# A change to a kernel

A Trainium2 kernel in Tile for eight cores. Each change is traced through the code before it is run; then its result is given, and at the end why.

## The inputs

From the reference program:

~~~python
D_MODEL = 2048
BATCH = 1
SEQ = 256
DEPTH = 1
ATTN_HEADS = 8
ATTN_HEAD_DIM = 128
MOBA_BLOCK = 256
MOBA_TOPK = 3
MOBA_Q_CHUNK = 64
REL_BUCKETS = 32
REL_MAX_DIST = 128
RET_HEADS = 8
RET_KEY_DIM = 128
RET_VAL_DIM = 256
RET_CHUNK = 128
ROPE_BASE = 10000.0
FFN_DIM = 5632
CONV_WIDTH = 3
EPS = 1e-6
ATTN_WIDTH = ATTN_HEADS * ATTN_HEAD_DIM
RET_QK_WIDTH = RET_HEADS * RET_KEY_DIM
RET_V_WIDTH = RET_HEADS * RET_VAL_DIM
IN_SPLITS = (ATTN_WIDTH, ATTN_WIDTH, ATTN_WIDTH, RET_QK_WIDTH, RET_QK_WIDTH,
             RET_V_WIDTH, RET_V_WIDTH, D_MODEL, D_MODEL)
IN_WIDTH = sum(IN_SPLITS)
N_MOD = 6
kernel_name = "hybrid_moba_retention_block"
_drawn_inputs = setup_float32
def setup_float32(seed: int = 0) -> dict:
    key = jax.random.key(0)
    ks = jax.random.split(key, 18)
    f32 = jnp.float32
    L = DEPTH
    def nrm(k, shape, scale):
        return jax.random.normal(k, shape, f32) * scale
    return {
        "x": nrm(ks[0], (BATCH, SEQ, D_MODEL), 1.0),
        "c": nrm(ks[1], (BATCH, D_MODEL), 1.0),
        "w_ada": nrm(ks[2], (L, D_MODEL, N_MOD * D_MODEL), D_MODEL ** -0.5),
        "b_ada": nrm(ks[3], (L, N_MOD * D_MODEL), 0.01),
        "norm1_g": 1.0 + nrm(ks[4], (L, D_MODEL), 0.02),
        "w_in": nrm(ks[5], (L, D_MODEL, IN_WIDTH), D_MODEL ** -0.5),
        "q_norm_g": 1.0 + nrm(ks[6], (L, ATTN_HEAD_DIM), 0.02),
        "k_norm_g": 1.0 + nrm(ks[7], (L, ATTN_HEAD_DIM), 0.02),
        "rel_bias": nrm(ks[8], (REL_BUCKETS, ATTN_HEADS), 0.3),
        "ret_norm_g": 1.0 + nrm(ks[9], (L, RET_V_WIDTH), 0.02),
        "w_attn_br": nrm(ks[10], (L, ATTN_WIDTH, D_MODEL), ATTN_WIDTH ** -0.5),
        "w_ret_br": nrm(ks[11], (L, RET_V_WIDTH, D_MODEL), RET_V_WIDTH ** -0.5),
        "w_o": nrm(ks[12], (L, D_MODEL, D_MODEL), D_MODEL ** -0.5),
        "norm2_g": 1.0 + nrm(ks[13], (L, D_MODEL), 0.02),
        "w_up": nrm(ks[14], (L, D_MODEL, 2 * FFN_DIM), D_MODEL ** -0.5),
        "conv_w": nrm(ks[15], (L, CONV_WIDTH, 2 * FFN_DIM), CONV_WIDTH ** -0.5),
        "conv_b": nrm(ks[16], (L, 2 * FFN_DIM), 0.01),
        "w_down": nrm(ks[17], (L, FFN_DIM, D_MODEL), FFN_DIM ** -0.5),
    }
def setup_float32(seed=0):
    import zlib
    import numpy as np
    out = dict(_drawn_inputs(seed))
    spreads = {}
    factors = {'b_ada': 3.424,
     'norm1_g': 5.321,
     'q_norm_g': 8.0,
     'k_norm_g': 8.0,
     'rel_bias': 10.779,
     'ret_norm_g': 8.0,
     'norm2_g': 14.28,
     'conv_b': 33.289}
    for name, (base, spread) in spreads.items():
        noise = np.random.default_rng([zlib.crc32(name.encode()), seed]).standard_normal(out[name].shape)
        drawn = base * np.exp(spread * noise) if base else spread * noise
        out[name] = __import__('jax').numpy.asarray(drawn.astype(out[name].dtype))
    for name, factor in factors.items():
        out[name] = (out[name] * factor).astype(out[name].dtype)
    return out
def setup_inputs():
    return {k: jnp.asarray(v).astype(jnp.bfloat16) for k, v in setup_float32(0).items()}
~~~

## The kernel

This version passes the check below.

~~~python
import math
import numpy as np
import ml_dtypes
import concourse.bass as bass
from concourse import mybir
BF = mybir.dt.bfloat16
F32 = mybir.dt.float32
ALU = mybir.AluOpType
ACT = mybir.ActivationFunctionType
AX = mybir.AxisListType
D = 2048
S = 256
KT = D // 128
FFN = 5632
FC = FFN // 8
EPS = 1e-6
GROUPS = [list(range(8))]
ALL8 = ("core_a", "core_b", "hbm")
def input_shard_spec():
    return {
        "x": (None, None, ALL8),
        "norm1_g": (None, ALL8),
        "norm2_g": (None, ALL8),
        "ret_norm_g": (None, ALL8),
        "rel_bias": (None, ALL8),
        "w_attn_br": (None, None, ALL8),
        "w_ret_br": (None, None, ALL8),
        "w_o": (None, None, ALL8),
        "w_down": (None, ALL8, None),
    }
def _bucket(n):
    n = np.maximum(np.asarray(n), 0)
    nf = np.maximum(n, 1).astype(np.float32)
    large = 16 + (np.log(nf / np.float32(16)) / np.float32(math.log(8.0)) * np.float32(16)).astype(np.int32)
    return np.where(n < 16, n, np.minimum(large, 31))
def _tables():
    onehot = np.zeros((33, 383), np.float32)
    for m in range(383):
        d = 255 - m
        if d >= 0:
            onehot[_bucket(d), m] = 1.0
        else:
            onehot[32, m] = 1.0
    half = 64
    freqs = np.power(np.float32(10000.0), -np.arange(half, dtype=np.float32) / half)
    ang = np.arange(S, dtype=np.float32)[None, :] * freqs[:, None]
    cos = np.concatenate([np.cos(ang), np.cos(ang)], 0)
    sin = np.concatenate([np.sin(ang), -np.sin(ang)], 0)
    rope = np.stack([cos, sin], 1)
    dec = np.zeros((8, 128, 256), np.float64)
    p = np.arange(128)[:, None]
    c = np.arange(256)[None, :]
    for h in range(8):
        g = 1.0 - 2.0 ** (-5.0 - h)
        dec[h] = np.where(c >= p, g ** np.maximum(c - p, 0), 0.0) * 128.0**-0.5
    eye = np.stack([np.eye(128), np.eye(128)[::-1]], 1)
    b = ml_dtypes.bfloat16
    return (onehot.astype(b), rope.astype(b), dec.astype(np.float32), eye.astype(b))
def kernel(tc, ins, outs):
    nc = tc.nc
    out = outs[0]
    onehot_np, rope_np, dec_np, eye_np = _tables()
    onehot_d = nc.inline_tensor(onehot_np, "onehot_tab")
    rope_d = nc.inline_tensor(rope_np, "rope_tab")
    dec_d = nc.inline_tensor(dec_np, "dec_tab")
    eye_d = nc.inline_tensor(eye_np, "eye_tab")
    ext_d = nc.dram_tensor("bias_ext", [1, 384], BF)
    V, A, T, G, SP = nc.vector, nc.scalar, nc.tensor, nc.gpsimd, nc.sync
    DI = mybir.DependencyInfo(mybir.DependencyClass.Sync, mybir.DependencyReason.DATA)
    pid = SP.partition_id()
    import contextlib
    with contextlib.ExitStack() as es:
        cst = es.enter_context(tc.sbuf_pool(name="cst", bufs=1))
        wp = es.enter_context(tc.sbuf_pool(name="wp", bufs=1))
        sb = es.enter_context(tc.sbuf_pool(name="sb", bufs=1))
        pa = es.enter_context(tc.psum_pool(name="pa", bufs=1))
        ssa = sb.tile([128, 8, 2], F32, name="ssa")
        hT8 = sb.tile([128, 8, 512], BF, name="hT8")
        eva = sb.tile([128, 8, 256], BF, name="eva")
        evr = sb.tile([128, 8, 512], BF, name="evr")
        ev3s = [sb.tile([128, 8, 256], BF, name=f"ev3_{h}") for h in range(2)]
        ev4 = sb.tile([128, 8, 2, 260], BF, name="ev4")
        cc = es.enter_context(tc.collective(
            replica_groups=GROUPS, shared_outs=[t[:] for t in (ssa, hT8, eva, evr, *ev3s, ev4)], sems=15))
        free_sems = list(cc.sems)
        es.enter_context(tc.manual_schedule())
        def psum(tag, dt=F32):
            bufs = {"acc": 5, "tr": 2, "mv": 1}[tag]
            return pa.tile([128, 2048 // (2 if dt == BF else 4)], dt, tag=tag, bufs=bufs, name=tag)
        def xchg(dst, src, **kw):
            sem = free_sems.pop(0)
            cc.remote_dma_broadcast_einops(dst, src, remote_sem=sem, **kw)
            cc.wait_inc(sem, 16, acquire=[dst])
        chain = []
        def wload1(dst, src, depth=3):
            d = SP.dma_start(out=dst, in_=src)
            if len(chain) >= depth:
                tc.add_manual_dep(d.ins, chain[-depth].ins.name, DI, reason="bounded queue")
            chain.append(d)
            return d
        def wload(dst, src, parts=2, depth=3, gate=None):
            n = dst.shape[1]
            for a in range(0, n, n // parts):
                d = wload1(dst[:, a:a + n // parts, :], src[:, a:a + n // parts, :], depth)
                if gate is not None:
                    tc.add_manual_dep(d.ins, gate.ins.name, DI, reason="exchange first")
                    gate = None
        w8 = lambda name, shape=(KT, 256): wp.tile([128, *shape], BF, tag="w8", bufs=8, name=name)
        kview = lambda ap: ap.rearrange("(k p) n -> p k n", p=128)
        win = ins["w_in"]
        wup = ins["w_up"]
        ada = {}
        def adaload(sec, **kw):
            ada[sec] = w8(f"ada{sec}")
            wload(ada[sec][:], kview(ins["w_ada"][0, :, bass.ds(pid * 256 + sec * 2048, 256)]), **kw)
        def winload(dst, col, n, **kw):
            wload(dst, kview(win[0, :, bass.ds(pid * n + col, n)]), **kw)
        rowsC = cst.tile([16, 128], BF, name="rowsC")
        rowsP = cst.tile([20, 128], BF, name="rowsP")
        rowsB = cst.tile([44, 128], BF, name="rowsB")
        xs = sb.tile([128, 2, 256], BF, name="xs")
        A.dma_start(out=xs[:], in_=ins["x"].rearrange("o (h p) n -> p (o h) n", p=128))
        eye = cst.tile([128, 2, 128], BF, name="eye")
        G.dma_start(out=eye[:], in_=eye_d[:, :, :])
        ident = eye[:, 0, :]
        anti = eye[:, 1, :]
        A.dma_start(out=rowsC[:], in_=ins["c"].rearrange("o (r p) -> (o r) p", p=128))
        mhalf = cst.tile([128, 4], F32, name="mhalf")
        V.memset(mhalf[:], -0.5)
        warm = cst.tile([128, 2], F32, name="warm")
        A.activation(warm[:], mhalf[:, 0:2], ACT.Tanh)
        for a, n, nm in ((12, 2, "norm1_g"), (14, 2, "norm2_g"), (16, 2, "ret_norm_g"), (18, 1, "q_norm_g"),
                         (19, 1, "k_norm_g")):
            A.dma_start(out=rowsP[a:a + n, :], in_=ins[nm].rearrange("o (r p) -> (o r) p", p=128))
        adaload(1)
        SP.dma_start(out=rowsP[0:12, :],
                     in_=ins["b_ada"].rearrange("o (s n) -> (o s) n", s=6)[:, bass.ds(pid * 256, 256)]
                     .rearrange("s (j p) -> s j p", p=128))
        adaload(0)
        relc = cst.tile([33, 1], BF, name="relc")
        V.memset(relc[32:33, :], -1.0e30)
        onehot = cst.tile([33, 383], BF, name="onehot")
        rope = cst.tile([128, 2, 256], BF, name="rope")
        dec = cst.tile([128, 256], F32, name="dec")
        acts = [sb.tile([128, 256], BF, name=f"act{i}") for i in range(6)]
        V.memset(acts[5][64:128, :], 0.0)
        onesb = cst.tile([128, 1], BF, name="onesb")
        V.memset(onesb[:], 1.0)
        onesf = cst.tile([128, 128], F32, name="onesf")
        V.memset(onesf[:], 1.0)
        ss0 = sb.tile([128, 2], F32, name="ss0")
        junk = sb.tile([128, 256], BF, name="junk")
        for h in range(2):
            V.scalar_tensor_tensor(junk[:], xs[:, h, :], 1.0, xs[:, h, :], ALU.mult, ALU.mult,
                                   accum_out=ss0[:, h:h + 1])
        xchg(ssa[:], ss0[:], repeat="R p f -> S p R f")
        G.dma_start(out=relc[0:32, :], in_=ins["rel_bias"][:, :])
        G.dma_start(out=onehot[:], in_=onehot_d[:, :])
        wsec = {}
        def secload(nm, col, **kw):
            wsec[nm] = w8("w" + nm)
            winload(wsec[nm][:], col, 256, **kw)
        secload("ga", 9216)
        pt = psum("tr", BF)
        T.transpose(pt[:, 0:16], rowsC[:], ident[0:16, 0:16])
        colC = cst.tile([128, 16], F32, name="colC")
        V.tensor_copy(colC[:], pt[:, 0:16])
        th = sb.tile([128, 16], F32, name="th")
        A.activation(th[:], colC[:], ACT.Tanh, scale=0.5)
        pxr = psum("tr", BF)
        for h in range(2):
            for j in range(2):
                T.transpose(pxr[:, j * 256 + h * 128:j * 256 + h * 128 + 128], xs[:, h, j * 128:(j + 1) * 128], ident)
        xT = sb.tile([128, 2, 256], BF, name="xT")
        V.tensor_copy(xT[:].rearrange("p a b -> p (a b)"), pxr[:, 0:512])
        sc = sb.tile([128, 16], F32, name="sc")
        V.scalar_tensor_tensor(sc[:], th[:], 1.0, colC[:], ALU.add, ALU.mult)
        csil = sb.tile([128, 16], BF, name="csil")
        V.tensor_scalar(csil[:], sc[:], 0.5, None, ALU.mult)
        mod = sb.tile([128, 6, 2], F32, name="mod")
        def modmm(sec):
            pm = psum("mv")
            for kk in range(0, KT, 8):
                for j in range(2):
                    for k in range(kk, kk + 8):
                        T.matmul(pm[:, j:j + 1], lhsT=ada[sec][:, k, j * 128:(j + 1) * 128], rhs=csil[:, k:k + 1],
                                 start=k == 0 and j == 0, stop=k == KT - 1 and j == 1)
            return pm
        def modadd(sec, pm):
            V.tensor_tensor(mod[:, sec, :], pm[:, 0:2], b_adac[:, sec, :], ALU.add)
        rs1 = sb.tile([128, 2], F32, name="rs1")
        V.tensor_reduce(rs1[:], ssa[:].rearrange("p r h -> p h r"), op=ALU.add, axis=AX.X)
        V.tensor_scalar(rs1[:], rs1[:], 1.0 / D, EPS, ALU.mult, ALU.add)
        rstd1 = sb.tile([128, 2], F32, name="rstd1")
        G.tensor_tensor(rstd1[:], rs1[:], mhalf[:, 0:2], ALU.pow)
        xn = sb.tile([128, 2, 256], BF, name="xn")
        for h in range(2):
            V.tensor_scalar(xn[:, h, :], xs[:, h, :], rstd1[:, h:h + 1], None, ALU.mult)
        pm1 = modmm(1)
        pt2 = psum("tr", BF)
        T.transpose(pt2[:, 0:20], rowsP[:], ident[0:20, 0:20])
        colA = cst.tile([128, 20], F32, name="colA")
        V.tensor_copy(colA[:], pt2[:, 0:20])
        b_adac = colA[:, 0:12].rearrange("p (s j) -> p s j", j=2)
        g1c, g2c, grc = colA[:, 12:14], colA[:, 14:16], colA[:, 16:18]
        modadd(1, pm1)
        A1 = sb.tile([128, 2], F32, name="A1")
        V.scalar_tensor_tensor(A1[:], mod[:, 1, :], 1.0, g1c, ALU.add, ALU.mult)
        pxn = psum("tr", BF)
        for h in range(2):
            for j in range(2):
                T.transpose(pxn[:, j * 256 + h * 128:j * 256 + h * 128 + 128], xn[:, h, j * 128:(j + 1) * 128], ident)
        pm0 = modmm(0)
        modadd(0, pm0)
        hown = sb.tile([128, 2, 256], BF, name="hown")
        for j in range(2):
            ho = V.tensor_scalar(hown[:, j, :], pxn[:, j * 256:(j + 1) * 256], A1[:, j:j + 1], mod[:, 0, j:j + 1],
                                 ALU.mult, ALU.add)
            xchg(hT8[:, :, j * 256:(j + 1) * 256], hown[:, j, :], repeat="R p f -> S p R f")
        hT = hT8[:].rearrange("p r (j t) -> p (r j) t", j=2)
        KO = list(range(0, KT, 2)) + list(range(1, KT, 2))
        pe = psum("mv")
        T.matmul(pe[0:1, 0:383], lhsT=relc[:], rhs=onehot[:], start=True, stop=True)
        extr = sb.tile([1, 384], BF, name="extr")
        V.tensor_copy(extr[:, 0:383], pe[0:1, 0:383])
        G.dma_start(out=rope[:], in_=rope_d[:, :, :])
        G.dma_start(out=ext_d[:, 0:383], in_=extr[:, 0:383])
        biasT = cst.tile([128, 256], BF, name="biasT")
        G.dma_start(out=biasT[:], in_=bass.AP(ext_d, 0, [[1, 128], [1, 256]]))
        wqk = w8("wqk")
        for i in range(2):
            winload(wqk[:, :, i * 128:(i + 1) * 128], 1024 * i, 128, gate=ho if i == 0 else None)
        wv = wp.tile([128, KT, 128], BF, name="wv")
        winload(wv[:], 2048, 128)
        cw = ins["conv_w"][0]
        for base, nt, src in ((0, 3, cw), (33, 1, ins["conv_b"])):
            for half in range(2):
                b0 = base + half * 5 * nt
                SP.dma_start(out=rowsB[b0:b0 + 5 * nt, :],
                             in_=src[:, bass.ds(pid * FC + half * FFN, 640)].rearrange("o (r p) -> o r p", p=128))
                SP.dma_start(out=rowsB[base + 10 * nt:base + 11 * nt, half * 64:half * 64 + 64],
                             in_=src[:, bass.ds(pid * FC + half * FFN + 640, 64)])
        SP.dma_start(out=dec[:], in_=dec_d[bass.ds(pid, 1), :, :].rearrange("o p c -> p (o c)"))
        wqk2 = w8("wqk2")
        for i in range(2):
            winload(wqk2[:, :, i * 128:(i + 1) * 128], 3072 + 1024 * i, 128)
        secload("vr", 5120)
        secload("gr", 7168, parts=4)
        secload("gb", 11264, parts=4)
        watt = wp.tile([128, 8, 256], BF, name="watt")
        wload(watt[:], kview(ins["w_attn_br"][0]), parts=2)
        wret = w8("wret")
        wload(wret[:], kview(ins["w_ret_br"][0]), parts=4)
        adaload(2, parts=4)
        wo = w8("wo")
        wload(wo[:], kview(ins["w_o"][0]), parts=4)
        adaload(4, parts=4)
        adaload(3, parts=4)
        up0 = []
        for half in range(2):
            t = w8(f"up0{half}")
            wload(t[:], kview(wup[0, :, bass.ds(pid * FC + half * FFN, 256)]), parts=4)
            up0.append(t)
        up1 = wp.tile([128, KT, 2, 448], BF, name="up1")
        for a in range(0, KT, 4):
            for half in range(2):
                wload1(up1[:, a:a + 4, half, :], kview(wup[0, :, bass.ds(pid * FC + half * FFN + 256, 448)])[:, a:a + 4, :])
        wd = []
        for kt in range(0, 6, 2):
            t = w8(f"wd{kt}", (2, D))
            for i in range(2):
                rows = 128 if kt + i < 5 else 64
                wload1(t[0:rows, i, :], ins["w_down"][0, (kt + i) * 128:(kt + i) * 128 + rows, :])
                wd.append(t[:, i, :])
        adaload(5)
        def proj_t(nm):
            p = psum("acc")
            for ks in (KO[:8], KO[8:]):
                for j in range(2):
                    for k in ks:
                        T.matmul(p[:, j * 256:(j + 1) * 256], lhsT=wsec[nm][:, k, j * 128:(j + 1) * 128],
                                 rhs=hT[:, k, :], start=k == 0 and j == 0, stop=k == KT - 1 and j == 1)
            return p
        def gate_tanh(nm):
            p = proj_t(nm)
            t = sb.tile([128, 2, 256], BF, name="t" + nm)
            A.activation(t[:].rearrange("p a b -> p (a b)"), p[:], ACT.Tanh, scale=0.5)
            return t
        tga = gate_tanh("ga")
        pqk = psum("acc")
        ss = sb.tile([128, 4], F32, name="ss")
        for h in range(2):
            for k in range(KT):
                T.matmul(pqk[:, h * 256:(h + 1) * 256], lhsT=hT[:, k, h * 128:(h + 1) * 128], rhs=wqk[:, k, :],
                         start=k == 0, stop=k == KT - 1)
            for qk in range(2):
                A.activation(junk[:, 0:128], pqk[:, h * 256 + qk * 128:h * 256 + qk * 128 + 128], ACT.Square,
                             accum_out=ss[:, h * 2 + qk:h * 2 + qk + 1])
        ssm = sb.tile([128, 4], F32, name="ssm")
        V.tensor_scalar(ssm[:], ss[:], 1.0 / 128, EPS, ALU.mult, ALU.add)
        rqk = sb.tile([128, 4], F32, name="rqk")
        G.tensor_tensor(rqk[:], ssm[:], mhalf[:], ALU.pow)
        qkn = sb.tile([128, 2, 2, 128], BF, name="qkn")
        for h in range(2):
            for qk in range(2):
                V.tensor_scalar(qkn[:, qk, h, :], pqk[:, h * 256 + qk * 128:h * 256 + qk * 128 + 128],
                                rqk[:, h * 2 + qk:h * 2 + qk + 1], None, ALU.mult)
        pva = psum("acc")
        for h in range(2):
            for k in range(KT):
                T.matmul(pva[:, h * 128:(h + 1) * 128], lhsT=hT[:, k, h * 128:(h + 1) * 128], rhs=wv[:, k, :],
                         start=k == 0, stop=k == KT - 1)
        vA = sb.tile([128, 2, 128], BF, name="vA")
        V.tensor_copy(vA[:].rearrange("p a b -> p (a b)"), pva[:, 0:256])
        pr = psum("acc")
        for qk in range(2):
            for k in range(KT):
                T.matmul(pr[:, qk * 256:(qk + 1) * 256], lhsT=wqk2[:, k, qk * 128:(qk + 1) * 128], rhs=hT[:, k, :],
                         start=k == 0, stop=k == KT - 1)
            if qk == 0:
                pq = psum("tr", BF)
                for i in range(2):
                    for h in range(2):
                        T.transpose(pq[:, i * 256 + h * 128:i * 256 + h * 128 + 128], qkn[:, i, h, :], ident)
        qT = sb.tile([128, 256], BF, name="qT")
        kTt = sb.tile([128, 256], BF, name="kTt")
        V.tensor_scalar(qT[:], pq[:, 0:256], colA[:, 18:19], None, ALU.mult)
        V.tensor_scalar(kTt[:], pq[:, 256:512], colA[:, 19:20], 128.0**-0.5, ALU.mult, ALU.mult)
        ps = psum("acc")
        s0, s1 = ps[:, 0:128], ps[:, 128:384]
        T.matmul(s0, lhsT=qT[:, 0:128], rhs=kTt[:, 0:128], start=True, stop=False)
        T.matmul(s0, lhsT=anti, rhs=biasT[:, 128:256], start=False, stop=True)
        T.matmul(s1, lhsT=qT[:, 128:256], rhs=kTt[:, :], start=True, stop=False)
        T.matmul(s1, lhsT=anti, rhs=biasT[:, 0:256], start=False, stop=True)
        nmx = sb.tile([128, 2], F32, name="nmx")
        sm = sb.tile([128, 2], F32, name="sm")
        pe_ = sb.tile([128, 384], F32, name="pexp")
        pn = sb.tile([128, 384], BF, name="pn")
        rsm = sb.tile([128, 2], F32, name="rsm")
        for h, (a, b) in enumerate(((0, 128), (128, 384))):
            V.tensor_reduce(nmx[:, h:h + 1], ps[:, a:b], op=ALU.max, axis=AX.X, negate=True)
            A.activation(pe_[:, a:b], ps[:, a:b], ACT.Exp, bias=nmx[:, h:h + 1], accum_out=sm[:, h:h + 1])
        qkr = sb.tile([128, 2, 256], BF, name="qkr")
        for qk in range(2):
            src = pr[:, qk * 256:(qk + 1) * 256]
            t1 = sb.tile([128, 256], F32, tag="t1", bufs=1, name="t1")
            t2 = sb.tile([128, 256], F32, tag="t2", bufs=1, name="t2")
            V.tensor_tensor(t1[:], src, rope[:, 0, :], ALU.mult)
            V.tensor_tensor(t2[0:64, :], src[64:128, :], rope[64:128, 1, :], ALU.mult)
            V.tensor_tensor(t2[64:128, :], src[0:64, :], rope[0:64, 1, :], ALU.mult)
            V.tensor_tensor(qkr[:, qk, :], t1[:], t2[:], ALU.add)
            if qk == 0:
                V.reciprocal(rsm[:], sm[:])
                for h, (a, b) in enumerate(((0, 128), (128, 384))):
                    V.tensor_scalar(pn[:, a:b], pe_[:, a:b], rsm[:, h:h + 1], None, ALU.mult)
        pv = psum("acc")
        for h in range(2):
            for k in range(KT):
                T.matmul(pv[:, h * 256:(h + 1) * 256], lhsT=hT[:, k, h * 128:(h + 1) * 128], rhs=wsec["vr"][:, k, :],
                         start=k == 0, stop=k == KT - 1)
        vR = sb.tile([128, 512], BF, name="vR")
        A.copy(vR[:], pv[:, :])
        pp = psum("tr", BF)
        for i in range(3):
            T.transpose(pp[:, i * 128:(i + 1) * 128], pn[:, i * 128:(i + 1) * 128], ident)
        pT = sb.tile([128, 384], BF, name="pT")
        V.tensor_copy(pT[:], pp[:, 0:384])
        pz = psum("acc")
        T.matmul(pz[:, 0:256], lhsT=qkr[:, 1, 0:128], rhs=qkr[:, 0, :], start=True, stop=True)
        T.matmul(pz[:, 256:384], lhsT=qkr[:, 1, 128:256], rhs=qkr[:, 0, 128:256], start=True, stop=True)
        sd = sb.tile([128, 384], BF, name="sd")
        V.tensor_tensor(sd[:, 0:256], pz[:, 0:256], dec[:], ALU.mult)
        V.tensor_tensor(sd[:, 256:384], pz[:, 256:384], dec[:, 0:128], ALU.mult)
        pg = psum("acc")
        def gr_mm(j):
            for k in range(KT):
                T.matmul(pg[:, j * 256:(j + 1) * 256], lhsT=wsec["gr"][:, k, j * 128:(j + 1) * 128], rhs=hT[:, k, :],
                         start=k == 0, stop=k == KT - 1)
        po = psum("acc")
        T.matmul(po[:, 0:128], lhsT=vA[:, 0, :], rhs=pT[:, 0:128], start=True, stop=True)
        T.matmul(po[:, 128:256], lhsT=vA[:, 0, :], rhs=pT[:, 128:256], start=True, stop=False)
        T.matmul(po[:, 128:256], lhsT=vA[:, 1, :], rhs=pT[:, 256:384], start=False, stop=True)
        mya = sb.tile([128, 256], BF, name="mya")
        A.copy(mya[:], po[:, 0:256])
        xchg(eva[:], mya[:], repeat="R p f -> S p R f")
        py = psum("acc")
        T.matmul(py[:, 0:256], lhsT=sd[:, 0:128], rhs=vR[:, 0:256], start=True, stop=True)
        T.matmul(py[:, 256:512], lhsT=sd[:, 128:256], rhs=vR[:, 0:256], start=True, stop=False)
        T.matmul(py[:, 256:512], lhsT=sd[:, 256:384], rhs=vR[:, 256:512], start=False, stop=True)
        st = sb.tile([128, 2, 6], F32, name="st")
        mv = sb.tile([128, 2, 2], F32, name="mv_")
        for h in range(2):
            V.bn_stats(st[:, h, :], py[:, h * 256:(h + 1) * 256])
            V.bn_aggr(mv[:, h, :], st[:, h, :])
        ve = sb.tile([128, 2], F32, name="ve")
        V.tensor_scalar(ve[:], mv[:, :, 1], EPS, None, ALU.add)
        rsr = sb.tile([128, 2], F32, name="rsr")
        G.tensor_tensor(rsr[:], ve[:], mhalf[:, 0:2], ALU.pow)
        gr_mm(0)
        tg = sb.tile([128, 512], BF, name="tg")
        sg = sb.tile([128, 512], BF, name="sg")
        A.activation(tg[:, 0:256], pg[:, 0:256], ACT.Tanh, scale=0.5)
        zr = sb.tile([128, 2, 256], BF, name="zr")
        for h in range(2):
            V.tensor_scalar(zr[:, h, :], py[:, h * 256:(h + 1) * 256], mv[:, h, 0:1], rsr[:, h:h + 1],
                            ALU.subtract, ALU.mult)
        V.scalar_tensor_tensor(sg[:, 0:256], tg[:, 0:256], 1.0, pg[:, 0:256], ALU.add, ALU.mult)
        gr_mm(1)
        A.activation(tg[:, 256:512], pg[:, 256:512], ACT.Tanh, scale=0.5)
        grh = sb.tile([128, 2], F32, name="grh")
        V.tensor_scalar(grh[:], grc, 0.5, None, ALU.mult)
        pzt = psum("tr", BF)
        for j in range(2):
            for h in range(2):
                T.transpose(pzt[:, j * 256 + h * 128:j * 256 + h * 128 + 128], zr[:, h, j * 128:(j + 1) * 128], ident)
        myr = sb.tile([128, 2, 256], BF, name="myr")
        V.scalar_tensor_tensor(myr[:, 0, :], pzt[:, 0:256], grh[:, 0:1], sg[:, 0:256], ALU.mult, ALU.mult)
        V.scalar_tensor_tensor(sg[:, 256:512], tg[:, 256:512], 1.0, pg[:, 256:512], ALU.add, ALU.mult)
        V.scalar_tensor_tensor(myr[:, 1, :], pzt[:, 256:512], grh[:, 1:2], sg[:, 256:512], ALU.mult, ALU.mult)
        xchg(evr[:], myr[:].rearrange("p a b -> p (a b)"), repeat="R p f -> S p R f")
        tgb = gate_tanh("gb")
        A.activation(warm[:], mhalf[:, 0:2], ACT.Silu)
        x1T = sb.tile([128, 2, 256], F32, name="x1T")
        x1b = sb.tile([128, 2, 256], BF, name="x1b")
        pba = psum("acc")
        for j in range(2):
            for r in range(8):
                T.matmul(pba[:, j * 256:(j + 1) * 256], lhsT=watt[:, r, j * 128:(j + 1) * 128], rhs=eva[:, r, :],
                         start=r == 0, stop=r == 7)
        u1 = sb.tile([128, 2, 256], F32, name="u1")
        V.scalar_tensor_tensor(u1[:], tga[:], 1.0, pba[:].rearrange("p (j t) -> p j t", j=2), ALU.add, ALU.mult)
        for h in range(2):
            hs = slice(h * 128, (h + 1) * 128)
            pb = psum("acc")
            for j in range(2):
                for k in range(KT):
                    o = 256 * (k % 2) + h * 128
                    T.matmul(pb[:, j * 128:j * 128 + 128], lhsT=wret[:, k, j * 128:(j + 1) * 128],
                             rhs=evr[:, k // 2, o:o + 128], start=k == 0, stop=k == KT - 1)
            u2 = sb.tile([128, 2, 128], F32, tag="u2", bufs=2, name="u2")
            V.scalar_tensor_tensor(u2[:], tgb[:, :, hs], 1.0, pb[:, 0:256].rearrange("p (j t) -> p j t", j=2),
                                   ALU.add, ALU.mult)
            m3 = sb.tile([128, 2, 128], BF, tag="m3", bufs=2, name="m3")
            V.tensor_tensor(m3[:], u1[:, :, hs], u2[:], ALU.add)
            xchg(ev3s[h][:], m3[:].rearrange("p a b -> p (a b)"), repeat="R p f -> S p R f")
        modadd(2, modmm(2))
        gate1h = sb.tile([128, 2], F32, name="gate1h")
        V.tensor_scalar(gate1h[:], mod[:, 2, :], 0.5, None, ALU.mult)
        ptb = psum("tr", BF)
        T.transpose(ptb[:, 0:44], rowsB[:], ident[0:44, 0:44])
        cv = cst.tile([128, 4, 11], F32, name="cv")
        wsum = cst.tile([128, 11], F32, name="wsum")
        A2 = sb.tile([128, 2], F32, name="A2")
        for h in range(2):
            hs = slice(h * 128, (h + 1) * 128)
            p = psum("acc")
            for j in range(2):
                for k in range(KT):
                    T.matmul(p[:, j * 128:j * 128 + 128], lhsT=wo[:, k, j * 128:(j + 1) * 128],
                             rhs=ev3s[h][:, k // 2, (k % 2) * 128:(k % 2) * 128 + 128], start=k == 0, stop=k == KT - 1)
            m4 = sb.tile([128, 260], BF, tag="m4", bufs=2, name="m4")
            sq = sb.tile([128, 2, 128], BF, tag="sq", bufs=2, name="sq")
            for j in range(2):
                V.scalar_tensor_tensor(x1T[:, j, hs], p[:, j * 128:j * 128 + 128], gate1h[:, j:j + 1], xT[:, j, hs],
                                       ALU.mult, ALU.add)
                A.activation(sq[:, j, :], x1T[:, j, hs], ACT.Square)
            if h == 0:
                modadd(4, modmm(4))
                V.scalar_tensor_tensor(A2[:], mod[:, 4, :], 1.0, g2c, ALU.add, ALU.mult)
            for j in range(2):
                V.tensor_scalar(m4[:, j * 129:j * 129 + 128], x1T[:, j, hs], A2[:, j:j + 1], None, ALU.mult)
            pss = psum("mv")
            for j in range(2):
                T.matmul(pss[:, 0:1], lhsT=sq[:, j, :], rhs=onesb[:], start=j == 0, stop=j == 1)
            V.tensor_copy(m4[:, 258:260].bitcast(F32), pss[:, 0:1])
            if h == 0:
                modadd(3, modmm(3))
            for j in range(2):
                V.tensor_copy(m4[:, j * 129 + 128:j * 129 + 129], mod[:, 3, j:j + 1])
            xchg(ev4[:, :, h, :].bitcast(F32), m4[:].bitcast(F32), repeat="R p f -> S p R f")
            G.tensor_copy(x1b[:, :, hs], x1T[:, :, hs])
            if h == 0:
                V.tensor_copy(cv[:, 0:3, 0:5], ptb[:, 0:15].rearrange("p (a b) -> p a b", a=3))
                V.tensor_copy(cv[:, 0:3, 5:10], ptb[:, 15:30].rearrange("p (a b) -> p a b", a=3))
                V.tensor_copy(cv[:, 0:3, 10], ptb[:, 30:33])
                V.tensor_copy(cv[:, 3, :], ptb[:, 33:44])
                V.tensor_tensor(wsum[:], cv[:, 0, :], cv[:, 1, :], ALU.add)
                V.tensor_tensor(wsum[:], wsum[:], cv[:, 2, :], ALU.add)
        wmix = wp.tile([128, KT, 128], BF, name="wmix")
        def up_w(ti, k):
            if ti == 10:
                return wmix[:, k, :]
            part, c = divmod(ti, 5)
            if c < 2:
                return up0[part][:, k, c * 128:(c + 1) * 128]
            return up1[:, k, part, (c - 2) * 128:(c - 1) * 128]
        rb = sb.tile([128, 2, 128], F32, name="rb")
        def rstd2(h):
            tot = sb.tile([128, 1], F32, tag="tot", bufs=2, name="tot")
            V.tensor_reduce(tot[:], ev4[:, :, h, 258:260].bitcast(F32).rearrange("p r o -> p (r o)"),
                            op=ALU.add, axis=AX.X)
            V.tensor_scalar(tot[:], tot[:], 1.0 / D, EPS, ALU.mult, ALU.add)
            rst = sb.tile([128, 1], F32, tag="rst", bufs=2, name="rst")
            G.tensor_tensor(rst[:], tot[:], mhalf[:, 0:1], ALU.pow)
            dg = sb.tile([128, 128], F32, tag="dg", bufs=2, name="dg")
            V.tensor_scalar(dg[:], ident, rst[:, 0:1], None, ALU.mult)
            return dg
        def rstd2b(h, dg):
            prb = psum("mv")
            T.matmul(prb[:, 0:128], lhsT=onesf[:], rhs=dg[:], start=True, stop=True)
            A.copy(rb[:, h, :], prb[:, 0:128])
        def up_mm(p, ti, hs):
            n = 129 * len(hs)
            o0 = 129 * hs[0]
            for k in range(KT):
                o = (k % 2) * 129
                T.matmul(p[:, o0:o0 + n], lhsT=up_w(ti, k), rhs=ev4[:, k // 2, hs[0]:hs[-1] + 1, o:o + 129],
                         start=k == 0, stop=k == KT - 1)
        stage = {}
        def evac(ti, p):
            pv2 = p[:, 0:258].rearrange("p (h t) -> p h t", h=2)
            u = sb.tile([128, 258], BF, tag="ub", bufs=4, name="ub")
            cbt = sb.tile([128, 1], F32, tag="cbt", bufs=4, name="cbt")
            V.tensor_scalar(u[:, 0:2], p[:, 128:129].to_broadcast([128, 2]), -1.0, None, ALU.mult)
            V.scalar_tensor_tensor(cbt[:], p[:, 128:129], wsum[:, ti:ti + 1], cv[:, 3, ti:ti + 1], ALU.mult, ALU.add)
            V.tensor_tensor(u[:, 2:258].rearrange("p (h t) -> p h t", h=2), pv2[:, :, 0:128], rb[:], ALU.mult)
            a1 = sb.tile([128, 256], F32, tag="a1", bufs=4, name="a1")
            A.activation(a1[:], u[:, 2:258], ACT.Identity, bias=cbt[:], scale=cv[:, 2, ti:ti + 1])
            stage[ti] = (u, a1)
        def tap1(ti):
            u, a1 = stage[ti]
            a2 = sb.tile([128, 256], F32, tag="a2", bufs=4, name="a2")
            V.scalar_tensor_tensor(a2[:], u[:, 1:257], cv[:, 1, ti:ti + 1], a1[:], ALU.mult, ALU.add)
            stage[ti] = (u, a2)
        def tap0(ti):
            u, a2 = stage[ti]
            a3 = sb.tile([128, 256], F32, tag="a3", bufs=4, name="a3")
            V.scalar_tensor_tensor(a3[:], u[:, 0:256], cv[:, 0, ti:ti + 1], a2[:], ALU.mult, ALU.add)
            stage[ti] = a3
            if ti >= 5:
                sgt = sb.tile([128, 256], F32, tag="sgt", bufs=2, name="sgt")
                src, dst = (a3[:], sgt[:]) if ti < 10 else (a3[64:128, :], sgt[0:64, :])
                A.activation(dst, src, ACT.Silu)
                stage["s", ti] = dst
        def prod(ti):
            if ti < 5:
                return
            if ti < 10:
                V.tensor_tensor(acts[ti - 5][:], stage[ti - 5][:], stage["s", ti], ALU.mult)
            else:
                V.tensor_tensor(acts[5][0:64, :], stage[10][0:64, :], stage["s", ti], ALU.mult)
        fifo = []
        def step(ti=None, p=None):
            fifo.append(ti)
            n = len(fifo)
            for lag, f in ((3, prod), (2, tap0), (1, tap1)):
                if n > lag and fifo[n - 1 - lag] is not None:
                    f(fifo[n - 1 - lag])
            if ti is not None:
                evac(ti, p)
        dg2 = sb.tile([128, 2, 128], BF, name="dg2")
        ev5 = [eva[:, :, 0:128], eva[:, :, 128:256], evr[:, :, 0:128], evr[:, :, 128:256]]
        def down(h, j):
            hs = slice(h * 128, (h + 1) * 128)
            P = ev3s[h][:].rearrange("p a b -> p (a b)")[:, j * 1024:(j + 1) * 1024]
            for q in range(2):
                p = psum("acc")
                for i in range(4):
                    nt = (q * 4 + i) * 2 + j
                    for kt in range(6):
                        T.matmul(p[:, i * 128:(i + 1) * 128], lhsT=wd[kt][:, nt * 128:(nt + 1) * 128],
                                 rhs=acts[kt][:, hs], start=kt == 0, stop=kt == 5)
                if q % 2:
                    A.copy(P[:, 512:1024], p[:])
                else:
                    V.tensor_copy(P[:, 0:512], p[:])
            xchg(ev5[2 * h + j], P, rearrange="R p (S f) -> S p R f")
        m6s = [sb.tile([128, 256], BF, name=f"m6_{h}") for h in range(2)]
        def total(h, j):
            hs = slice(h * 128, (h + 1) * 128)
            js = slice(j * 128, (j + 1) * 128)
            pf = psum("acc")
            T.matmul(pf[:, 0:128], lhsT=x1b[:, j, hs], rhs=ident, start=True, stop=False)
            for s in range(8):
                T.matmul(pf[:, 0:128], lhsT=ev5[2 * h + j][:, s, :], rhs=dg2[:, j, :], start=False, stop=s == 7)
            V.tensor_copy(m6s[h][:, js], pf[:, 0:128])
        def finish(h):
            hs = slice(h * 128, (h + 1) * 128)
            ev6 = hT8[:, :, h * 256:(h + 1) * 256]
            xchg(ev6, m6s[h][:], repeat="R p f -> S p R f")
            SP.dma_start(out=out[0, hs, :].rearrange("t (r n) -> t r n", r=8), in_=ev6)
        order = [0, 5, 1, 6, 2, 7, 3, 8, 4, 9, 10]
        first = [psum("acc") for _ in range(4)]
        up_mm(first[0], order[0], [0])
        dgs = rstd2(0)
        up_mm(first[1], order[1], [0])
        rstd2b(0, dgs)
        up_mm(first[2], order[2], [0])
        up_mm(first[3], order[3], [0])
        dgs = rstd2(1)
        G.tensor_copy(wmix[:].rearrange("p k (a n) -> p k a n", a=2), up1[:, :, :, 384:448])
        G.memset(wd[5][64:128, :], 0.0)
        for i, ti in enumerate(order):
            if i < 4:
                up_mm(first[i], ti, [1])
                if i == 0:
                    rstd2b(1, dgs)
                step(ti, first[i])
            else:
                p = psum("acc")
                up_mm(p, ti, [0, 1])
                step(ti, p)
        pm5 = modmm(5)
        for _ in range(3):
            step()
        modadd(5, pm5)
        for j in range(2):
            V.tensor_scalar(dg2[:, j, :], ident, mod[:, 5, j:j + 1], None, ALU.mult)
        down(0, 0)
        down(0, 1)
        down(1, 0)
        total(0, 0)
        total(0, 1)
        finish(0)
        down(1, 1)
        total(1, 0)
        total(1, 1)
        finish(1)
~~~

## The check

Each version is built for the chip and then run in the instruction-level simulator with its race detector on. The run must end, and the outputs must be finite and agree with the reference within bounds. A version can fail by a data race, a semaphore race, a deadlock, NaN or inf, wrong values, a read of memory that it has not written, or a refusal by the build. The simulator fills memory that was never written with NaN and refuses most reads of bytes that still belong to an earlier tile. Tile gives a tile its slot at its first write; tiles of one tag take their slots in the order in which the code first writes them, while other ready work may be reordered; a deadlock over slots is found when the kernel is built.

## Change 1, to the kernel above

~~~diff
--- before.py
+++ after.py
@@ -251,16 +251,17 @@
         wload(watt[:], kview(ins["w_attn_br"][0]), parts=2)
         wret = w8("wret")
         wload(wret[:], kview(ins["w_ret_br"][0]), parts=4)
-        adaload(2, parts=4)
         wo = w8("wo")
-        wload(wo[:], kview(ins["w_o"][0]), parts=4)
-        adaload(4, parts=4)
-        adaload(3, parts=4)
+        wload(wo[:], kview(ins["w_o"][0]), parts=4, depth=4)
+        adaload(2, parts=4, depth=4)
+        adaload(4, parts=4, depth=4)
         up0 = []
         for half in range(2):
             t = w8(f"up0{half}")
-            wload(t[:], kview(wup[0, :, bass.ds(pid * FC + half * FFN, 256)]), parts=4)
+            wload(t[:], kview(wup[0, :, bass.ds(pid * FC + half * FFN, 256)]), parts=4, depth=4)
             up0.append(t)
+            if half == 0:
+                adaload(3, parts=4, depth=4)
         up1 = wp.tile([128, KT, 2, 448], BF, name="up1")
         for a in range(0, KT, 4):
             for half in range(2):
@@ -371,11 +372,12 @@
         sd = sb.tile([128, 384], BF, name="sd")
         V.tensor_tensor(sd[:, 0:256], pz[:, 0:256], dec[:], ALU.mult)
         V.tensor_tensor(sd[:, 256:384], pz[:, 256:384], dec[:, 0:128], ALU.mult)
-        pg = psum("acc")
         def gr_mm(j):
+            pg = psum("acc")
             for k in range(KT):
-                T.matmul(pg[:, j * 256:(j + 1) * 256], lhsT=wsec["gr"][:, k, j * 128:(j + 1) * 128], rhs=hT[:, k, :],
+                T.matmul(pg[:, 0:256], lhsT=wsec["gr"][:, k, j * 128:(j + 1) * 128], rhs=hT[:, k, :],
                          start=k == 0, stop=k == KT - 1)
+            return pg
         po = psum("acc")
         T.matmul(po[:, 0:128], lhsT=vA[:, 0, :], rhs=pT[:, 0:128], start=True, stop=True)
         T.matmul(po[:, 128:256], lhsT=vA[:, 0, :], rhs=pT[:, 128:256], start=True, stop=False)
@@ -396,17 +398,17 @@
         V.tensor_scalar(ve[:], mv[:, :, 1], EPS, None, ALU.add)
         rsr = sb.tile([128, 2], F32, name="rsr")
         G.tensor_tensor(rsr[:], ve[:], mhalf[:, 0:2], ALU.pow)
-        gr_mm(0)
+        pg0 = gr_mm(0)
         tg = sb.tile([128, 512], BF, name="tg")
         sg = sb.tile([128, 512], BF, name="sg")
-        A.activation(tg[:, 0:256], pg[:, 0:256], ACT.Tanh, scale=0.5)
+        A.activation(tg[:, 0:256], pg0[:, 0:256], ACT.Tanh, scale=0.5)
         zr = sb.tile([128, 2, 256], BF, name="zr")
         for h in range(2):
             V.tensor_scalar(zr[:, h, :], py[:, h * 256:(h + 1) * 256], mv[:, h, 0:1], rsr[:, h:h + 1],
                             ALU.subtract, ALU.mult)
-        V.scalar_tensor_tensor(sg[:, 0:256], tg[:, 0:256], 1.0, pg[:, 0:256], ALU.add, ALU.mult)
-        gr_mm(1)
-        A.activation(tg[:, 256:512], pg[:, 256:512], ACT.Tanh, scale=0.5)
+        V.scalar_tensor_tensor(sg[:, 0:256], tg[:, 0:256], 1.0, pg0[:, 0:256], ALU.add, ALU.mult)
+        pg1 = gr_mm(1)
+        A.activation(tg[:, 256:512], pg1[:, 0:256], ACT.Tanh, scale=0.5)
         grh = sb.tile([128, 2], F32, name="grh")
         V.tensor_scalar(grh[:], grc, 0.5, None, ALU.mult)
         pzt = psum("tr", BF)
@@ -415,7 +417,7 @@
                 T.transpose(pzt[:, j * 256 + h * 128:j * 256 + h * 128 + 128], zr[:, h, j * 128:(j + 1) * 128], ident)
         myr = sb.tile([128, 2, 256], BF, name="myr")
         V.scalar_tensor_tensor(myr[:, 0, :], pzt[:, 0:256], grh[:, 0:1], sg[:, 0:256], ALU.mult, ALU.mult)
-        V.scalar_tensor_tensor(sg[:, 256:512], tg[:, 256:512], 1.0, pg[:, 256:512], ALU.add, ALU.mult)
+        V.scalar_tensor_tensor(sg[:, 256:512], tg[:, 256:512], 1.0, pg1[:, 0:256], ALU.add, ALU.mult)
         V.scalar_tensor_tensor(myr[:, 1, :], pzt[:, 256:512], grh[:, 1:2], sg[:, 256:512], ALU.mult, ALU.mult)
         xchg(evr[:], myr[:].rearrange("p a b -> p (a b)"), repeat="R p f -> S p R f")
         tgb = gate_tanh("gb")
@@ -443,49 +445,63 @@
             m3 = sb.tile([128, 2, 128], BF, tag="m3", bufs=2, name="m3")
             V.tensor_tensor(m3[:], u1[:, :, hs], u2[:], ALU.add)
             xchg(ev3s[h][:], m3[:].rearrange("p a b -> p (a b)"), repeat="R p f -> S p R f")
-        modadd(2, modmm(2))
-        gate1h = sb.tile([128, 2], F32, name="gate1h")
-        V.tensor_scalar(gate1h[:], mod[:, 2, :], 0.5, None, ALU.mult)
         ptb = psum("tr", BF)
         T.transpose(ptb[:, 0:44], rowsB[:], ident[0:44, 0:44])
         cv = cst.tile([128, 4, 11], F32, name="cv")
         wsum = cst.tile([128, 11], F32, name="wsum")
+        V.tensor_copy(cv[:, 0:3, 0:5], ptb[:, 0:15].rearrange("p (a b) -> p a b", a=3))
+        V.tensor_copy(cv[:, 0:3, 5:10], ptb[:, 15:30].rearrange("p (a b) -> p a b", a=3))
+        V.tensor_copy(cv[:, 0:3, 10], ptb[:, 30:33])
+        V.tensor_copy(cv[:, 3, :], ptb[:, 33:44])
+        V.tensor_tensor(wsum[:], cv[:, 0, :], cv[:, 1, :], ALU.add)
+        V.tensor_tensor(wsum[:], wsum[:], cv[:, 2, :], ALU.add)
+        gate1h = sb.tile([128, 2], F32, name="gate1h")
         A2 = sb.tile([128, 2], F32, name="A2")
-        for h in range(2):
-            hs = slice(h * 128, (h + 1) * 128)
+        m4s = [sb.tile([128, 260], BF, name=f"m4_{h}") for h in range(2)]
+        for j in range(2):
+            V.memset(m4s[0][:, j * 129 + 128:j * 129 + 129], 0.0)
+        def wo_mm(h):
             p = psum("acc")
             for j in range(2):
                 for k in range(KT):
                     T.matmul(p[:, j * 128:j * 128 + 128], lhsT=wo[:, k, j * 128:(j + 1) * 128],
                              rhs=ev3s[h][:, k // 2, (k % 2) * 128:(k % 2) * 128 + 128], start=k == 0, stop=k == KT - 1)
-            m4 = sb.tile([128, 260], BF, tag="m4", bufs=2, name="m4")
+            return p
+        def x1_half(h, p):
+            hs = slice(h * 128, (h + 1) * 128)
             sq = sb.tile([128, 2, 128], BF, tag="sq", bufs=2, name="sq")
             for j in range(2):
                 V.scalar_tensor_tensor(x1T[:, j, hs], p[:, j * 128:j * 128 + 128], gate1h[:, j:j + 1], xT[:, j, hs],
                                        ALU.mult, ALU.add)
                 A.activation(sq[:, j, :], x1T[:, j, hs], ACT.Square)
-            if h == 0:
-                modadd(4, modmm(4))
-                V.scalar_tensor_tensor(A2[:], mod[:, 4, :], 1.0, g2c, ALU.add, ALU.mult)
-            for j in range(2):
-                V.tensor_scalar(m4[:, j * 129:j * 129 + 128], x1T[:, j, hs], A2[:, j:j + 1], None, ALU.mult)
+            return sq
+        def ss_mm(h, sq):
             pss = psum("mv")
             for j in range(2):
                 T.matmul(pss[:, 0:1], lhsT=sq[:, j, :], rhs=onesb[:], start=j == 0, stop=j == 1)
-            V.tensor_copy(m4[:, 258:260].bitcast(F32), pss[:, 0:1])
-            if h == 0:
-                modadd(3, modmm(3))
+            V.tensor_copy(m4s[h][:, 258:260].bitcast(F32), pss[:, 0:1])
+        def z_half(h):
+            hs = slice(h * 128, (h + 1) * 128)
             for j in range(2):
-                V.tensor_copy(m4[:, j * 129 + 128:j * 129 + 129], mod[:, 3, j:j + 1])
-            xchg(ev4[:, :, h, :].bitcast(F32), m4[:].bitcast(F32), repeat="R p f -> S p R f")
-            G.tensor_copy(x1b[:, :, hs], x1T[:, :, hs])
-            if h == 0:
-                V.tensor_copy(cv[:, 0:3, 0:5], ptb[:, 0:15].rearrange("p (a b) -> p a b", a=3))
-                V.tensor_copy(cv[:, 0:3, 5:10], ptb[:, 15:30].rearrange("p (a b) -> p a b", a=3))
-                V.tensor_copy(cv[:, 0:3, 10], ptb[:, 30:33])
-                V.tensor_copy(cv[:, 3, :], ptb[:, 33:44])
-                V.tensor_tensor(wsum[:], cv[:, 0, :], cv[:, 1, :], ALU.add)
-                V.tensor_tensor(wsum[:], wsum[:], cv[:, 2, :], ALU.add)
+                V.tensor_scalar(m4s[h][:, j * 129:j * 129 + 128], x1T[:, j, hs], A2[:, j:j + 1], None, ALU.mult)
+        def send4(h):
+            xchg(ev4[:, :, h, :].bitcast(F32), m4s[h][:].bitcast(F32), repeat="R p f -> S p R f")
+        po0 = wo_mm(0)
+        pm2 = modmm(2)
+        modadd(2, pm2)
+        V.tensor_scalar(gate1h[:], mod[:, 2, :], 0.5, None, ALU.mult)
+        sq0 = x1_half(0, po0)
+        po1 = wo_mm(1)
+        ss_mm(0, sq0)
+        sq1 = x1_half(1, po1)
+        pm4 = modmm(4)
+        modadd(4, pm4)
+        V.scalar_tensor_tensor(A2[:], mod[:, 4, :], 1.0, g2c, ALU.add, ALU.mult)
+        z_half(0)
+        send4(0)
+        ss_mm(1, sq1)
+        z_half(1)
+        G.tensor_copy(x1b[:], x1T[:])
         wmix = wp.tile([128, KT, 128], BF, name="wmix")
         def up_w(ti, k):
             if ti == 10:
@@ -521,8 +537,8 @@
             pv2 = p[:, 0:258].rearrange("p (h t) -> p h t", h=2)
             u = sb.tile([128, 258], BF, tag="ub", bufs=4, name="ub")
             cbt = sb.tile([128, 1], F32, tag="cbt", bufs=4, name="cbt")
-            V.tensor_scalar(u[:, 0:2], p[:, 128:129].to_broadcast([128, 2]), -1.0, None, ALU.mult)
-            V.scalar_tensor_tensor(cbt[:], p[:, 128:129], wsum[:, ti:ti + 1], cv[:, 3, ti:ti + 1], ALU.mult, ALU.add)
+            V.tensor_scalar(u[:, 0:2], p[:, 257:258].to_broadcast([128, 2]), -1.0, None, ALU.mult)
+            V.scalar_tensor_tensor(cbt[:], p[:, 257:258], wsum[:, ti:ti + 1], cv[:, 3, ti:ti + 1], ALU.mult, ALU.add)
             V.tensor_tensor(u[:, 2:258].rearrange("p (h t) -> p h t", h=2), pv2[:, :, 0:128], rb[:], ALU.mult)
             a1 = sb.tile([128, 256], F32, tag="a1", bufs=4, name="a1")
             A.activation(a1[:], u[:, 2:258], ACT.Identity, bias=cbt[:], scale=cv[:, 2, ti:ti + 1])
@@ -563,17 +579,16 @@
         def down(h, j):
             hs = slice(h * 128, (h + 1) * 128)
             P = ev3s[h][:].rearrange("p a b -> p (a b)")[:, j * 1024:(j + 1) * 1024]
-            for q in range(2):
-                p = psum("acc")
-                for i in range(4):
-                    nt = (q * 4 + i) * 2 + j
-                    for kt in range(6):
-                        T.matmul(p[:, i * 128:(i + 1) * 128], lhsT=wd[kt][:, nt * 128:(nt + 1) * 128],
-                                 rhs=acts[kt][:, hs], start=kt == 0, stop=kt == 5)
-                if q % 2:
-                    A.copy(P[:, 512:1024], p[:])
-                else:
-                    V.tensor_copy(P[:, 0:512], p[:])
+            ps = [psum("acc") for _ in range(2)]
+            for kts in (range(0, 4), range(4, 6)):
+                for q in range(2):
+                    for i in range(4):
+                        nt = (q * 4 + i) * 2 + j
+                        for kt in kts:
+                            T.matmul(ps[q][:, i * 128:(i + 1) * 128], lhsT=wd[kt][:, nt * 128:(nt + 1) * 128],
+                                     rhs=acts[kt][:, hs], start=kt == 0 and i == 0, stop=kt == 5 and i == 3)
+            V.tensor_copy(P[:, 0:512], ps[0][:])
+            A.copy(P[:, 512:1024], ps[1][:])
             xchg(ev5[2 * h + j], P, rearrange="R p (S f) -> S p R f")
         m6s = [sb.tile([128, 256], BF, name=f"m6_{h}") for h in range(2)]
         def total(h, j):
@@ -589,12 +604,17 @@
             ev6 = hT8[:, :, h * 256:(h + 1) * 256]
             xchg(ev6, m6s[h][:], repeat="R p f -> S p R f")
             SP.dma_start(out=out[0, hs, :].rearrange("t (r n) -> t r n", r=8), in_=ev6)
-        order = [0, 5, 1, 6, 2, 7, 3, 8, 4, 9, 10]
+        order = [0, 1, 5, 6, 2, 7, 3, 8, 4, 9, 10]
         first = [psum("acc") for _ in range(4)]
         up_mm(first[0], order[0], [0])
         dgs = rstd2(0)
         up_mm(first[1], order[1], [0])
         rstd2b(0, dgs)
+        pm3 = modmm(3)
+        modadd(3, pm3)
+        for j in range(2):
+            V.tensor_copy(m4s[1][:, j * 129 + 128:j * 129 + 129], mod[:, 3, j:j + 1])
+        send4(1)
         up_mm(first[2], order[2], [0])
         up_mm(first[3], order[3], [0])
         dgs = rstd2(1)
~~~

### Trace

1. The diff, hunk by hunk.
   - Weight loads: `wo` moves ahead of `ada2`, `ada3` goes between the two `up0` tiles, and `depth=4` is passed. Touches tag `w8` (8 slots) and the SP queue.
   - `gr_mm`: each call takes its own `acc` bank, columns 0:256.
   - Readers of `pg` become readers of `pg0` and `pg1`.
   - Middle block: split into `wo_mm`, `x1_half`, `ss_mm`, `z_half`, `send4`. `m4` becomes `m4s[0..1]`, the `cv`/`wsum` copies move up, and `x1b` is copied once.
   - `evac`: the shift column is 257 instead of 128.
   - `down`: two `acc` banks, kt split 0..3 and 4..5, new start/stop flags.
   - `order` begins 0, 1, 5, 6. `modmm(3)` and `send4(1)` sit after `rstd2b(0, dgs)`.

2. `w8` slots. First writes run ada1, ada0, wga, wqk, wqk2, wvr, wgr, wgb, filling eight. Then wret takes ada1's slot, wo ada0's, ada2 wga's, ada4 wqk's, up00 wqk2's, ada3 wvr's, up01 wgr's, wd0 wgb's, wd2 wret's. wd4 and ada5 take the slots of wo and ada2, in either order. Does SP block on a reader that itself needs a later SP load? up01 waits for `gr_mm(1)`, which needs only `gr` and `hT`. wd0 waits for `gate_tanh("gb")`, and wd2 for the `pb` matmuls over `wret`. wd4 and ada5 wait for `wo_mm(1)` and `modmm(2)`, whose weights stand far earlier in the queue. Every wait points backwards, so there is no cycle.

3. `depth=4` makes a load depend on `chain[-4]`, an earlier load; `len(chain) >= depth` holds long before. `adaload(sec, **kw)` forwards both keywords to `wload`, and 16 // 4 gives four pieces of four. Legal.

4. `acc` has five slots, given in first-write order to tga, pqk, pva, pr, ps, pv, pz, po, py, pg0, pg1, tgb, pba, pb0, pb1, po0, po1, first[0..3], then the i=4 tile. Counting five back, it is enough for pg1 that pv and the tiles before it are free: `A.copy(vR[:], pv[:, :])` precedes it. For pb0 the same holds of py: the two `zr` operations come before. For first[3] it holds of po0: `x1_half(0, po0)`. The i=4 tile needs po1 free: `x1_half(1, po1)`. Each release stands earlier and depends on nothing later.

5. `gr_mm` writes 0:256 with `start=k == 0`. Tanh and the `sg` product read `pg0[:, 0:256]` and `pg1[:, 0:256]`, while the destinations keep 0:256 and 256:512. Shapes agree.

6. The single `mv` bank. PE order: pm2, pss(0), pm4, pss(1), prb(0), pm3, prb(1), pm5. Vector evacuates pm2 in `modadd(2, pm2)`, pss(0) in its `tensor_copy`, pm4 in `modadd(4, pm4)`, pss(1) likewise, and pm3 in `modadd(3, pm3)`. ScalarE evacuates prb. Could `ss_mm(0)` wait on something behind it? It needs `sq0`, hence `gate1h`, hence pm2, all earlier. No loop. `sq` has two buffers for two tiles.

7. New names and first reads. `cv` and `wsum` come from `ptb`, written just before by the transpose of `rowsB`; all 44 rows are loaded earlier. `gate1h` precedes `x1_half(0, po0)`, and `A2` precedes `z_half(0)`. Are all 260 columns of each `m4s` tile written before sending? m4s[0]: 0:128 and 129:257 from `z_half(0)`, 128 and 257 from `V.memset`, 258:260 from `ss_mm`. m4s[1]: the same ranges, with 128 and 257 from `mod[:, 3, j:j + 1]` before `send4(1)`. Complete; the fp32 bitcast starts at byte 516, a multiple of 4. `x1b` is copied after both halves of `x1T`.

8. Shift column. `up_mm` for half 1 writes from 129 with 129 columns, so 257 is the product of the weights and half 1's shift column. Half 0 carries zeros, so column 128 holds zero and `evac` no longer reads it. `evac` reads `p[:, 257:258]` after half 1 is done for every ti. Same value as before.

9. Reordered `send4(1)`. Does it stall the work it needs? `modadd(3)` needs ada3 and the bank after `rstd2b(0)`; that needs only the half 0 exchange. first[0..3] on half 0 need only ev4's half 0. The half 1 reduction in `rstd2(1)` is coded after `send4(1)`. Cores run alike, so no core withholds what another awaits. Could a peer's half 1 data hit bytes being read? `ev4[:, :, 1, :]` is disjoint from `ev4[:, :, 0, :]`. Disjoint.

10. Remote reuse of `eva` and `evr` by `ev5`. A peer reaches `down` only after `evac`, which needs every core's half 1 exchange. That send depends on po1, which follows pba and both `pb` on the in-order PE; the Trainium skill's TensorE page says matmuls complete in program order. Local reads of `eva`, `evr` and `ev3s` are therefore past. There are still 1+2+1+1+2+2+4+2 = 15 exchanges against `sems=15`.

11. `down` flags. In ps[0], kt=0 i=0 starts and clears the bank's bits. i=0 kt=1..3 adds; i=1 kt=0 finds clear bits and overwrites, then adds; i=2 and 3 likewise. The second pass, kt=4, 5, finds bits set and adds. The Trainium skill's PSUM page describes exactly this: `first_mm` only on the first matmul in a bank, with disjoint columns. Nothing else starts in that bank meanwhile, as ps[1] is another bank. The copies follow the last matmul. Stop has no effect there on hardware by the same page.

12. New `order` and the taps. a3 (4 buffers) is written for 0, 1, 5, 6 at steps 2, 3, 4, 5. At step 5 `prod(5)` reads a3(0), before step 6 writes a3(2). At step 6 `prod` for 6 runs first and reads a3(1), before step 7 writes a3(7). Middle: step 8 has prod(7) reading stage[2]. Last: step 13 has prod(10) reading stage[10]. sgt (2 buffers): 5 at step 4, 6 at 5, 7 at step 7 after prod(5). No premature reuse and no slot cycle. first[0] and first[1] read only up00; first[2] reads up01, loaded by then without dependence on later work.

13. Weighing. No step led to a fault. The riskiest new accesses are the split accumulation in `down`, closed by `start=kt==0 and i==0` on a bank of its own, and the late `send4(1)`, closed by the m4s[1] writes before it and by the disjoint half index. The internals of the exchange primitive are not printed, which leaves some doubt. The forecast is that the version passes.

Verdict before the run: it passes the check (chance of passing: 88 in 100).

### Result

The version passed the check.

## Why change 1 passed

A near version deadlocked:

~~~text
concourse.bass_interp.DeadlockException: Deadlock detected!
Tile mv_963 (needed by I-964, InstMatmult from kernel.py::186) is waiting for a slot of tag 'mv' (without tag= or offset=, a tile's tag is its name) of pool 'pa' (bufs=1); all of that tag's slots are held by mv_955.
If the tiles on a line above must be live at the same time, raise bufs= for their tag or give some of them another tag.
Core 0, ins I-965, InstMatmult from kernel.py::186 deadlocked waiting for instruction I-964, InstMatmult from kernel.py::186 to start in instruction I-965
[cut]
~~~

From that version to this one:

~~~diff
--- before.py
+++ after.py
@@ -476,12 +476,11 @@
                 A.activation(sq[:, j, :], x1T[:, j, hs], ACT.Square)
             return sq
-        def ss_mm(sq):
+        def ss_mm(h, sq):
             pss = psum("mv")
             for j in range(2):
                 T.matmul(pss[:, 0:1], lhsT=sq[:, j, :], rhs=onesb[:], start=j == 0, stop=j == 1)
-            return pss
-        def z_half(h, pss):
+            V.tensor_copy(m4s[h][:, 258:260].bitcast(F32), pss[:, 0:1])
+        def z_half(h):
             hs = slice(h * 128, (h + 1) * 128)
-            V.tensor_copy(m4s[h][:, 258:260].bitcast(F32), pss[:, 0:1])
             for j in range(2):
                 V.tensor_scalar(m4s[h][:, j * 129:j * 129 + 128], x1T[:, j, hs], A2[:, j:j + 1], None, ALU.mult)
@@ -494,13 +493,13 @@
         sq0 = x1_half(0, po0)
         po1 = wo_mm(1)
-        pss0 = ss_mm(sq0)
+        ss_mm(0, sq0)
         sq1 = x1_half(1, po1)
         pm4 = modmm(4)
         modadd(4, pm4)
         V.scalar_tensor_tensor(A2[:], mod[:, 4, :], 1.0, g2c, ALU.add, ALU.mult)
-        z_half(0, pss0)
+        z_half(0)
         send4(0)
-        pss1 = ss_mm(sq1)
-        z_half(1, pss1)
+        ss_mm(1, sq1)
+        z_half(1)
         G.tensor_copy(x1b[:], x1T[:])
         wmix = wp.tile([128, KT, 128], BF, name="wmix")
~~~

The weak place is the `mv` tag, which has one slot: `bufs = {"acc": 5, "tr": 2, "mv": 1}[tag]`. Between `pm2` and `prb`, the tiles `pss` (half 0), `pm4` and `pss` (half 1) pass through it, and each must be read out before the next is first written. For the first of them the line that ensures this is `V.tensor_copy(m4s[h][:, 258:260].bitcast(F32), pss[:, 0:1])`, now inside `ss_mm(h, sq)`. `ss_mm(0, sq0)` stands before `pm4 = modmm(4)`, so the Vector queue meets the copy before `modadd(4, pm4)`.

In the near version the copy stood in `z_half(0, pss0)`, after `modadd(4, pm4)` and `A2`. The matmuls of `pm4` waited for the slot held by `pss0`; its only reader sat on Vector behind `modadd(4, pm4)`, which waited for `pm4`. The message says that `mv_963`, needed by I-964, waits for a slot of `mv` held by `mv_955`; these are `pm4` and `pss0`. Counted from the first hunk's header, line 186 is the matmul in `modmm`, and `pm4` is the only `modmm` tile whose predecessor in the tag is read after it.

The rule has two parts: one slot for all `mv` tiles, from the code and the message, and the written order on VectorE, which `es.enter_context(tc.manual_schedule())` in the code fixes. `pss1` was safe even there, since `z_half(1, pss1)` followed at once.

On a chip. No chip run of this version is shown, and a pass in the simulator leaves that open.

The trace in hindsight. Step 6 decided it: it lists the `mv` tiles in order and names the Vector copy inside `ss_mm` as the one that frees `pss(0)`. It tested only whether `ss_mm(0)` waits on later work. It did not spell out that `pm4` needs that copy to stand ahead of `modadd(4, pm4)` on Vector, which is what the near version broke.

Step 2 is false in saying that `gr_mm(1)` "needs only `gr` and `hT`": its matmuls also need a free `acc` slot, which step 4 looks at. The 15 exchanges, the 260 columns and the tap steps recount correctly. The pass settles the doubt about exchange internals for the simulator only.

To carry over. When a reduction's PSUM tile is split from its evacuation in a tag with one buffer, check that its reader stands in its engine's queue before any instruction that waits for the next tile of that tag.
